# A change to a kernel

A Trainium2 kernel in Tile for eight cores. Each change is traced through the code before it is run; then its result is given, and at the end why.

## The inputs

From the reference program:

~~~python
D_MODEL = 1024
BATCH = 1
SEQ = 2048
DEPTH = 1
N_META = 16
MIX_WIDTH = 2 * D_MODEL
DN_HEAD_DIM = 128
DN_WIDTH = D_MODEL
DN_HEADS = DN_WIDTH // DN_HEAD_DIM
DN_CONV = 4
CHUNK = 64
SC_WIDTH = MIX_WIDTH - DN_WIDTH
SC_CONV = 3
EPS = 1e-6
SPLITS = (
    3 * DN_WIDTH,
    4 * DN_WIDTH,
    4 * DN_WIDTH + DN_HEADS,
    4 * DN_WIDTH + 2 * DN_HEADS,
    4 * DN_WIDTH + 2 * DN_HEADS + SC_WIDTH,
    4 * DN_WIDTH + 2 * DN_HEADS + 2 * SC_WIDTH,
    4 * DN_WIDTH + 2 * DN_HEADS + 3 * SC_WIDTH,
)
IN_COLS = 4 * DN_WIDTH + 2 * DN_HEADS + 4 * SC_WIDTH
kernel_name = "hymba_gdn_shortconv_hybrid"
_drawn_inputs = setup_float32
def setup_float32(seed: int = 0) -> dict:
    key = jax.random.key(0)
    ks = jax.random.split(key, 12)
    x = jax.random.normal(ks[0], (BATCH, SEQ, D_MODEL), jnp.float32)
    meta_tokens = jax.random.normal(ks[1], (N_META, D_MODEL), jnp.float32)
    norm_g = 1.0 + 0.02 * jax.random.normal(ks[2], (DEPTH, D_MODEL), jnp.float32)
    w_in = jax.random.normal(ks[3], (DEPTH, D_MODEL, IN_COLS), jnp.float32) * (D_MODEL ** -0.5)
    dn_conv_w = jax.random.normal(ks[4], (DEPTH, DN_CONV, 3 * DN_WIDTH), jnp.float32) * (DN_CONV ** -0.5)
    dn_A_log = jnp.log(jax.random.uniform(ks[5], (DEPTH, DN_HEADS), jnp.float32, 1.0, 16.0))
    dt = jnp.exp(jax.random.uniform(ks[6], (DEPTH, DN_HEADS), jnp.float32, np.log(1e-3), np.log(1e-1)))
    dn_dt_bias = dt + jnp.log(-jnp.expm1(-dt))
    dn_out_g = 1.0 + 0.02 * jax.random.normal(ks[7], (DEPTH, DN_HEAD_DIM), jnp.float32)
    sc_conv_w = jax.random.normal(ks[8], (DEPTH, SC_CONV, SC_WIDTH), jnp.float32) * (SC_CONV ** -0.5)
    w_out = jax.random.normal(ks[9], (DEPTH, MIX_WIDTH, D_MODEL), jnp.float32) * (MIX_WIDTH ** -0.5)
    final_g = 1.0 + 0.02 * jax.random.normal(ks[10], (D_MODEL,), jnp.float32)
    return {"x": x, "meta_tokens": meta_tokens, "norm_g": norm_g, "w_in": w_in,
            "dn_conv_w": dn_conv_w, "dn_A_log": dn_A_log, "dn_dt_bias": dn_dt_bias,
            "dn_out_g": dn_out_g, "sc_conv_w": sc_conv_w, "w_out": w_out, "final_g": final_g}
def setup_float32(seed=0):
    import zlib
    import numpy as np
    out = dict(_drawn_inputs(seed))
    spreads = {}
    factors = {'meta_tokens': 3.271, 'norm_g': 2.956, 'dn_out_g': 7.781, 'final_g': 2.921}
    for name, (base, spread) in spreads.items():
        noise = np.random.default_rng([zlib.crc32(name.encode()), seed]).standard_normal(out[name].shape)
        drawn = base * np.exp(spread * noise) if base else spread * noise
        out[name] = __import__('jax').numpy.asarray(drawn.astype(out[name].dtype))
    for name, factor in factors.items():
        out[name] = (out[name] * factor).astype(out[name].dtype)
    return out
def setup_inputs():
    return {k: jnp.asarray(v).astype(jnp.bfloat16) for k, v in setup_float32(0).items()}
~~~

## The kernel

This version passes the check below. Parts that the changes do not touch are left out, as marked.

~~~python
import numpy as np
import ml_dtypes
import concourse.bass as bass
from concourse import mybir
from concourse.libnrt import PhysicalAddress, physical_to_logical_core_id
from concourse.replica_groups import get_dma_mask_from_physical
BF = mybir.dt.bfloat16
F32 = mybir.dt.float32
ALU = mybir.AluOpType
ACTF = mybir.ActivationFunctionType
GROUP = [list(range(8))]
D = 1024
NM = 16
NT = 17
POS = NT * 128
EPS = 1e-6
# ... lines 17 to 20 left out
def _consts():
    i = np.arange(128)
    ident = np.eye(128, dtype=np.float32)
    cum = (i[:, None] <= i[None, :]).astype(np.float32)
    strict = np.where(i[None, :] > i[:, None], 0.0, NEG).astype(np.float32)
    incl = np.where(i[None, :] >= i[:, None], 0.0, NEG).astype(np.float32)
    m1t = ((i[None, :] == i[:, None] + 1) & (i[:, None] % 2 == 0)).astype(np.float32)
    lev = []
    for b in LEVELS[:-1]:
        kb, ib = i[:, None] // b, i[None, :] // b
        lev.append(((kb + 1 == ib) & (kb % 2 == 0)).astype(np.float32))
    bf = np.concatenate([ident, strict, incl, m1t] + lev, axis=1)
    return bf.astype(ml_dtypes.bfloat16), cum
# ... lines 34 to 40 stand in the diff
        self.chains.append([prio, 0.0, None, gen])
    def run(self):
        while self.chains:
            ok = []
            for c in self.chains:
                if c[2] is not None and c[2] in self.ev:
                    c[1] = max(c[1], self.ev[c[2]])
                    c[2] = None
                if c[2] is None:
                    ok.append(c)
# ... lines 51 to 58 left out
            except StopIteration:
                self.chains = [d for d in self.chains if d is not c]
                continue
            if r[0] == "wait":
                c[2] = r[1]
            elif r[0] == "sig":
                self.ev[r[1]] = max(self.t, c[1])
            elif r[0] == "bg":
                now = max(self.t, c[1])
                for e, d in r[2]:
                    now = max(now + 0.12, self.eng[e]) + d
                    self.eng[e] = now
# ... lines 71 to 83 left out
def kernel(tc, ins, outs):
    nc = tc.nc
    out = outs[0]
    V, S, P, T = nc.vector, nc.scalar, nc.gpsimd, nc.tensor
    x, w_in, w_out = ins["x"], ins["w_in"], ins["w_out"]
    pid = nc.partition_id()
# ... lines 90 to 99 left out
    ):
        xo = big.tile([128, 2, D], BF, name="xo")
        nc.sync.dma_start(out=xo[:, 0, :], in_=x[0, bass.ds(pid * 128, 128), :])
        C = big.tile([128, cbf.shape[1]], BF, name="C")
# ... lines 104 to 107 left out
        ident = C[:, 0:128]
# ... lines 109 to 115 left out
        wqkv = big.tile([128, 3, 8, 128], BF, name="wqkv", tag="wqkv")
# ... lines 117 to 133 left out
        ones1 = big.tile([128, 1], BF, name="ones1")
        V.memset(ones1[:], 1.0)
        mhalf = big.tile([128, 4], F32, name="mhalf")
        V.memset(mhalf[:], -0.5)
        eb = big.tile([128, 1], F32, name="eb")
        V.memset(eb[:], EPS)
        hm = big.tile([128, 8, 128], BF, name="hm", tag="hm")
# ... lines 141 to 144 left out
        def rsq(a):
            p, n = a.shape
            P.tensor_scalar(a, a, EPS, None, ALU.add)
            P.tensor_tensor(a, a, mhalf[0:p, 0:n], ALU.pow)
        def stats(src, n):
            ss = work.tile([128, 1], F32, name="ss", bufs=3)
            xs = work.tile([128, D], BF, name="xs", tag="xs", bufs=3)
# ... lines 152 to 154 left out
        def scaled(src, n, st):
            xs, ss = st
# ... lines 157 to 162 left out
        def bank(shape, name):
            tag = BT[bank_n[0] % 6]
            bank_n[0] += 1
            return ps.tile(shape, F32, name=name, tag=tag, bufs=2)
        def transp(xs, n, k0, k1):
            pt = bank([128, 4, 128], "pt")
# ... lines 169 to 174 left out
        st0 = stats(xo[:, 0, :], 128)
        st1 = stats(xo[:, 1, :], 128)
        stm = stats(xm[:], NM)
        xs0 = scaled(xo[:, 0, :], 128, st0)
        pp = ps.tile([128, 24], F32, name="pp", tag="s", bufs=1)
        T.matmul(pp[:, 0:8], lhsT=pr[0:8, :], rhs=ident[0:8, 0:8], start=True, stop=True)
        gT = big.tile([128, 8], F32, name="gT")
        V.tensor_copy(gT[:], pp[:, 0:8])
# ... lines 183 to 185 left out
        sp = big.tile([128, 2, NT], F32, name="sp")
        def exchange(dst, src):
            with tc.collective(replica_groups=GROUP, shared_outs=[dst], sems=1) as cc:
                cc.remote_dma_broadcast_einops(dst, src, remote_sem=cc.sems[0], rearrange="R p S c -> S p R c")
                cc.wait_inc(cc.sems[0], 16, acquire=[dst])
        bc = []
        xss = {0: xs0}
        with tc.collective(replica_groups=GROUP, shared_outs=[hx[0][:], hx[1][:]], sems=len(PIECES)) as cc:
            for n, (i, k0, k1) in enumerate(PIECES):
                if i not in xss:
                    xss[i] = scaled(xo[:, i, :], 128, st1)
                pt = transp(xss[i], 128, k0, k1)
                V.tensor_tensor(hmine[i][:, k0:k1, :], pt[:, 0:k1 - k0, :],
                                gT[:, k0:k1].unsqueeze(2).to_broadcast([128, k1 - k0, 128]), ALU.mult)
                cc.remote_dma_broadcast_einops(
                    hx[i][:, :, k0:k1, :].rearrange("p r k t -> p r (k t)"),
                    hmine[i][:, k0:k1, :].rearrange("p k t -> p (k t)"),
                    remote_sem=cc.sems[n], repeat="R p c -> S p R c")
                bc.append(cc.last_trigger)
# ... lines 205 to 210 stand in the diff
        for k in range(8):
            T.matmul(pt[:, k, :], lhsT=xs[:NM, k * 128:(k + 1) * 128], rhs=ident[0:NM, 0:NM], start=True, stop=True)
        V.tensor_tensor(hm[:, :, 112:128], pt[:], gT[:].unsqueeze(2).to_broadcast([128, 8, NM]), ALU.mult)
        pab = ps.tile([128, 3, 16], F32, name="pab", tag="o", bufs=1)
        for i in range(3):
            for k in range(8):
                T.matmul(pab[:, i, :], lhsT=hmine[i][:, k, :] if i < 2 else hm[:, k, :], rhs=wab[:, k, :], start=(k == 0), stop=(k == 7))
        V.tensor_copy(abm[:].rearrange("p s i h -> p i h s"), pab[:].rearrange("p i (h s) -> p i h s", h=2))
        exchange(abr[:].rearrange("p r i h -> p r (i h)"), abm[:].rearrange("p s i h -> p s (i h)"))
        def params():
            pp = ps.tile([128, 24], F32, name="pp2", tag="s", bufs=1)
# ... lines 222 to 227 stand in the diff
            V.tensor_scalar(na[:], na[:], -1.0, None, ALU.mult)
        def late(o, i_, n=2):
            after(nc.sync.dma_start(out=o, in_=i_), bc[n])
        cum = big.tile([128, 128], F32, name="cum")
        late(cum[:], cf32_d[:, :])
        wz = big.tile([128, 8, 128], BF, name="wz")
        late(wz[:], wv[:, :, bass.ds(pid * 128 + 3072, 128)], 4)
        wsc = big.tile([128, 4, 8, 128], BF, name="wsc")
        for s in (1, 2, 0, 3):
            late(wsc[:, s], wv[:, :, bass.ds(pid * 128 + 4112 + s * 1024, 128)], 4)
        late(C[:, 512:], cbf_d[:, 512:], 4)
        wo = big.tile([128, 16, D], BF, name="wo")
        wov = w_out[0].rearrange("(k p) c -> p k c", p=128)
        for n in (2, 3, 0, 1):
            late(wo[:, 4 * n:4 * n + 4, :], wov[:, 4 * n:4 * n + 4, :], 4)
        fg = big.tile([128, D], BF, name="fg")
        late(fg[:], ins["final_g"][:].unsqueeze(0).to_broadcast([128, D]), 4)
        qk = big.tile([128, 2, POS], BF, name="qk")
        vT = big.tile([128, POS], BF, name="vT")
        P.memset(qk[:, :, 0:112], 0.0)
        P.memset(vT[:, 0:112], 0.0)
        pre = [big.tile([128, 3 + NM + 2048], BF, name=f"pre{s}", tag=f"pre{s}") for s in range(3)]
        for s in range(3):
            P.memset(pre[s][:, 0:3], 0.0)
        G = big.tile([128, 2, NT], F32, name="G")
        g = big.tile([128, NT], F32, name="g")
        def gates_g():
            for h, sc, bi in ((0, 1.0, hdf[:, 1:2]), (1, -1.0, 0.0)):
                S.activation(sp[:, h, 0:1], abr[:, 0, 2, h:h + 1], ACTF.Softplus, scale=sc, bias=bi)
                S.activation(sp[:, h, 1:17].rearrange("p (i r) -> p r i", i=2), abr[:, :, 0:2, h], ACTF.Softplus, scale=sc, bias=bi)
            V.tensor_scalar(g[:], sp[:, 0, :], na[:], None, ALU.mult)
        def gates_cum():
            pg = ps.tile([128, 2, NT], F32, name="pg", tag="s", bufs=1)
# ... lines 261 to 267 stand in the diff
            return hx[w // 2][:, 4 * (w % 2):4 * (w % 2) + 4, k, :]
        def gproj(w, wi, dst_ps):
            for k in range(8):
                rhs = hm[:, k, 112:128] if wi == 0 else rhs_of(wi, k)
                T.matmul(dst_ps, lhsT=w[:, k, :], rhs=rhs, start=(k == 0), stop=(k == 7))
                if wi:
                    yield (0.263, ())
            if wi == 0:
                yield (0.2, ())
        def drain(gen):
            for _ in gen:
# ... lines 279 to 295 stand in the diff
                if wi:
# ... lines 297 to 308 stand in the diff
                if not one:
                    lag.remove(one)
        def squares(wi):
            t0, n = span(wi)
            lo, hi = (0, 128) if wi == 0 else (112 + t0, 112 + t0 + n)
# ... lines 314 to 324 stand in the diff
            drain(gproj(wz, wi, pz[:]))
            S.activation(zs[:, 512 * (wi - 1):512 * wi], pz[:], ACTF.Silu)
        pend = []
        pms = {}
        for n, (i, k0, k1) in enumerate(PIECES[:3]):
            if n == 2:
                params()
                pm0 = ps.tile([128, 3, 16], F32, name="pm0", tag="s", bufs=1)
                for s in (2, 1, 0):
                    drain(gproj(wqkv[:, s], 0, pm0[:, s, :]))
            for wi in (1, 2):
                for s in (2, 1, 0):
                    if k0 == 0:
                        pms[wi, s] = bank([128, 512], "pm")
                    for k in range(k0, k1):
                        T.matmul(pms[wi, s][:], lhsT=wqkv[:, s, k, :], rhs=rhs_of(wi, k), start=(k == 0), stop=(k == 7))
        gates_g()
        for s in (2, 1, 0):
            conv(0, s, pm0[:, s, :])
# ... lines 344 to 413 stand in the diff
                pb = fbank("pb")
# ... lines 415 to 482 stand in the diff
            V.tensor_scalar(e[:, 0, :], e[:, 0, :], -0.5 * float(np.log(128.0)), None, ALU.add)
# ... lines 484 to 490 stand in the diff
            S.activation(s2[:], e[:, 1, :], ACTF.Exp)
            V.tensor_scalar(s2[:], s2[:], -1.0, None, ALU.mult)
# ... lines 493 to 508 stand in the diff
            def __init__(self, gi, cs):
                self.gi, self.cs, self.n = gi, cs, len(cs)
                self.np = 0
            def t(self, name):
                return name if self.n > 1 else name + "_0"
            @property
            def b(self):
                return 2 if self.n > 1 else 1
            @property
# ... lines 518 to 521 left out
                return 4 if self.n > 1 else 1
            def ps(self, shape, name):
                if self.n > 1:
                    return ps.tile(shape, F32, name=name, tag="dA" if self.gi % 2 else "dB", bufs=2)
                self.np += 1
                return ps.tile(shape, F32, name=name, tag="so"[self.np % 2], bufs=1)
        def chain(G_):
# ... lines 529 to 564 stand in the diff
                pk = dp([128, 2, 256], "pk")
                for m in range(h, h + m2):
                    c = cs[m]
                    T.matmul(pk[:, m - h, :], lhsT=qk[:, 1, c * 128:(c + 1) * 128], rhs=qk[:, :, c * 128:(c + 1) * 128],
                             start=True, stop=True)
                V.scalar_tensor_tensor(nT[:, h:h + m2, :], pk[:, 0:m2, 128:256], -1.0, D1[:, h:h + m2, :], ALU.mult, ALU.mult)
                V.tensor_tensor(kq[:, h:h + m2, 1, :], pk[:, 0:m2, 0:128], D2[:, h:h + m2, :], ALU.mult)
                yield (0.26, [("D", 0.35), ("D", 0.35)] if h or n == 1 else (), [] if h or n == 1 else [("D", 0.7)])
            nTb = {}
            def mask(b, eng):
                nTb[b] = work.tile([128, n, 128], BF, name="nTb", tag=G_.t("nTb"), bufs=6 if n > 1 else 3)
                eng.tensor_tensor(nTb[b][:], nT[:], levm[b].unsqueeze(1).to_broadcast([128, n, 128]), ALU.mult)
            XX = work.tile([128, 2, n, 128], BF, name="XX", tag=G_.t("XX"), bufs=G_.b)
            V.tensor_tensor(XX[:, 1, 0:n, :], nT[:, 0:n, :], m1t.unsqueeze(1).to_broadcast([128, n, 128]), ALU.mult)
            V.tensor_tensor(XX[:, 1, 0:n, :], XX[:, 1, 0:n, :], ident.unsqueeze(1).to_broadcast([128, n, 128]), ALU.add)
            yield ("bg", f"init{G_.gi}", [("D", 0.34 * f), ("D", 0.34 * f)])
            mask(2, V)
            yield ("bg", f"m{G_.gi}_2", [("D", 0.34 * f)])
            mask(4, V)
            yield ("bg", f"m{G_.gi}_4", [("D", 0.34 * f)])
            mask(8, P)
            yield ("bg", f"m{G_.gi}_8", [("P", 1.1 * f)])
            vn = work.tile([128, n, 2, 128], BF, name="vn", tag=G_.t("vn"), bufs=G_.b)
            for h in range(0, n, 2):
                m2 = min(2, n - h)
                pt = dp([128, 2, 256], "ptk")
                for m in range(h, h + m2):
# ... lines 592 to 599 stand in the diff
            yield ("wait", f"init{G_.gi}")
            px = dp([128, 4, 128], "px")
            for m in range(n):
                T.matmul(px[:, m, :], lhsT=XX[:, 1, m, :], rhs=ident, start=True, stop=True)
            S.copy(XX[:, 0, 0:n, :], px[:, 0:n, :])
            yield (0.26 * f, [("A", 0.48 * f)])
            vX0 = XX[:]
            for b in LEVELS:
                if n == 1 and b >= NM:
                    break
                nb = 64 // b
                Y = yfull[b, G_.gi % 2]
# ... lines 612 to 614 left out
                if b == 64:
                    for m in range(n):
                        T.matmul(py[64:128, m, :], lhsT=nT[0:64, m, 64:128], rhs=XX[0:64, 0, m, 0:64], start=True, stop=True)
                    S.copy(Y[64:128, 0:n, 0:64], py[64:128, 0:n, :])
                else:
                    yield ("wait", f"m{G_.gi}_{b}")
                    for m in range(n):
                        T.matmul(py[:, m, :], lhsT=nTb[b][:, m, :], rhs=vX[:, 0, m, :, 0, :], start=True, stop=True)
                    S.copy(vY[:, 0:n, :, 0, :], py[:, 0:n, :].rearrange("p c (m b) -> p c m b", b=b))
                if n > 1 and b in (4, 8):
                    mask(4 * b, P)
                    yield ("bg", f"m{G_.gi}_{4 * b}", [("P", 1.1 * f)])
                yield (0.14 * f, [("A", 0.33)])
                pz = dp([128, 2, 4, 64], "pz2")
                for m in range(n):
                    T.matmul(pz[:, 1, m, :], lhsT=Y[:, m, :], rhs=vX[:, 1, m, :, 1, :], start=True, stop=True)
                if b == 64:
                    V.tensor_tensor(vX[:, 1, 0:n, 0, 1, :], pz[:, 1, 0:n, :], vX[:, 1, 0:n, 0, 1, :], ALU.add)
                    yield (0.14 * f, [("D", 0.34)])
                    break
                for m in range(n):
                    T.matmul(pz[:, 0, m, :], lhsT=XX[:, 1, m, :], rhs=vY[:, m, :, 0, :], start=True, stop=True)
                a = XX[:]
                both = bass.AP(a.tensor, a.offset, [a.ap[0], [n * 128 + b, 2], [2 * b, n * nb], [1, b]])
                src = pz[:, :, 0:n, :].rearrange("p s c (m b) -> p s (c m) b", b=b)
                V.tensor_tensor(both, src, both, ALU.add)
                yield (0.28 * f, [("D", 0.6)])
            uw = work.tile([128, n, 2, 128], BF, name="uw", tag=G_.t("uw"), bufs=G_.b3)
            at = work.tile([128, n, 128], BF, name="at", tag=G_.t("at"), bufs=G_.b3)
            qe = work.tile([128, n, 128], BF, name="qe", tag=G_.t("qe"), bufs=G_.b3)
            for h in range(0, n, 2):
                m2 = min(2, n - h)
                pu = dp([128, 2, 256], "pu")
                for m in range(h, h + m2):
                    T.matmul(pu[:, m - h, :], lhsT=XX[:, 1, m, :], rhs=vn[:, m, :, :], start=True, stop=True)
                S.copy(uw[:, h:h + m2, :, :], pu[:, 0:m2, :].rearrange("p c (s d) -> p c s d", s=2))
                yield (0.26, [("A", 0.48)] if h or n == 1 else (), [] if h else [("A", 0.48)])
            for h in range(0, n, 2):
                m2 = min(2, n - h)
                pa = dp([128, 2, 256], "pa")
                for m in range(h, h + m2):
                    T.matmul(pa[:, m - h, :], lhsT=uw[:, m, 1, :], rhs=kq[:, m, :, :], start=True, stop=True)
                S.copy(at[:, h:h + m2, :], pa[:, 0:m2, 0:128])
                V.tensor_tensor(qe[:, h:h + m2, :], pa[:, 0:m2, 128:256],
                                qd[:, h * 128:(h + m2) * 128].rearrange("p (c d) -> p c d", d=128), ALU.add)
                yield (0.26, [("A", 0.34)], [("D", 0.34)])
            G_.kq, G_.uw, G_.at, G_.qe = kq, uw, at, qe
            yield ("sig", f"uw{G_.gi}")
        Sbs = {}
# ... lines 664 to 670 stand in the diff
                        T.matmul(pS, lhsT=G_.kq[:, m, 0, :], rhs=G_.uw[:, m, 0, :], start=True, stop=(c == 0))
# ... lines 672 to 684 stand in the diff
                m = m0 + j
# ... lines 686 to 692 stand in the diff
            rsq(so[:, 0:w])
            yield (0, [("P", 0.8)])
            for j in range(w):
                S.activation(og[:, j, :], po[:, j, :], ACTF.Copy, scale=so[:, j:j + 1])
            yield (0, [("A", 0.25 * w)])
            for j in range(w):
                T.matmul(po[:, 2 + j, :], lhsT=og[:, j, :], rhs=ident, start=True, stop=True)
            i, s0 = (c0 - 1) // 8, (c0 - 1) % 8
            V.scalar_tensor_tensor(mixd[i][:, s0:s0 + w, :], po[:, 2:2 + w, :], dog,
# ... lines 702 to 709 stand in the diff
                yield from one
        g0 = Grp(0, [0])
        gs = [Grp(1 + i, list(range(1 + 4 * i, 5 + 4 * i))) for i in range(4)]
        def chain2(a, b):
# ... lines 714 to 729 stand in the diff
~~~

## The check

Each version is built for the chip and then run in the instruction-level simulator with its race detector on. The run must end, and the outputs must be finite and agree with the reference within bounds. A version can fail by a data race, a semaphore race, a deadlock, NaN or inf, wrong values, a read of memory that it has not written, or a refusal by the build. The simulator fills memory that was never written with NaN and refuses most reads of bytes that still belong to an earlier tile. Tile gives a tile its slot at its first write; tiles of one tag take their slots in the order in which the code first writes them, while other ready work may be reordered; a deadlock over slots is found when the kernel is built. The race detector takes semaphore waits and drains, with what follows from them, as order. Queue order serves between TensorE's matmuls and transposes, except in the row-tile case below; on another engine it does not order a compute instruction's write after an earlier compute instruction's read, whatever the distance. It also counts as data races, when nothing orders them, two engines on one PSUM bank and 32-partition quadrant, reads included; two matmuls from different row tiles of one tiling mode into one bank and quadrant; and two Pool instructions in which different Q7 cores both read or both write the same 16 partitions, the cores being counted from each operand's start partition. A wait on an engine's compute instruction covers its earlier compute instructions. Most reads of SBUF or PSUM bytes last written under another tensor's name are refused, padding included.

## Change 1, to the kernel above

~~~diff
--- before.py
+++ after.py
@@ -34,7 +34,7 @@
 class Sched:
     def __init__(self):
         self.t = 0.0
-        self.eng = {"A": 0.0, "D": 0.0, "P": 0.0, "X": 0.0}
+        self.eng = {"A": 3.0, "D": 4.0, "P": 0.0, "X": 0.0}
         self.ev = {}
         self.chains = []
     def add(self, prio, gen):
@@ -205,6 +205,7 @@
             for n, (i, k0, k1) in enumerate(PIECES):
                 cc.wait_inc(cc.sems[n], 16, acquire=[hx[i][:, :, k0:k1, :]])
         prT = big.tile([128, 24], F32, name="prT")
+        prh = big.tile([128, 12], F32, name="prh")
         dog = prT[:, 23:24]
         xs = scaled(xm[:], NM, stm)
         pt = ps.tile([128, 8, NM], F32, name="ptm", tag="s", bufs=1)
@@ -222,6 +223,7 @@
             T.matmul(pp[:], lhsT=pr[:], rhs=ident[0:24, 0:24], start=True, stop=True)
             V.tensor_copy(prT[:, 8:20], pp[:, 8:20])
             V.tensor_scalar(prT[:, 20:23], pp[:, 20:23], 0.5, None, ALU.mult)
+            V.tensor_scalar(prh[:], pp[:, 8:20], 0.5, None, ALU.mult)
             V.tensor_copy(prT[:, 23:24], pp[:, 23:24])
             V.tensor_copy(hdf[:], hd[:])
             S.activation(na[:], hdf[:, 0:1], ACTF.Exp)
@@ -261,7 +263,6 @@
             T.matmul(pg[:, 0, :], lhsT=cum[:], rhs=g[:], start=True, stop=True)
             T.matmul(pg[:, 1, :], lhsT=onesf[:], rhs=g[:], start=True, stop=True)
             V.tensor_copy(G[:], pg[:])
-        pss = ps.tile([128, 2, NT], F32, name="pss", tag="o", bufs=1)
         zs = big.tile([128, 2048], BF, name="zs")
         def rhs_of(wi, k):
             w = wi - 1
@@ -279,17 +280,20 @@
                 pass
         def span(wi):
             return (0, NM) if wi == 0 else (NM + 512 * (wi - 1), 512)
-        taps = lambda s: [prT[:, 8 + 3 * j + s:9 + 3 * j + s] for j in range(4)]
+        def taps(s, wi):
+            src, o = (prT, 8) if wi < 3 else (prh, 0)
+            return [src[:, o + 3 * j + s:o + 1 + 3 * j + s] for j in range(4)]
         lag = []
         def conv(wi, s, pm):
             t0, n = span(wi)
             S.copy(pre[s][:, 3 + t0:3 + t0 + n], pm[:, 0:n])
-            cv = work.tile([128, 512], BF, name="cv", tag="cv", bufs=5)
-            tp = taps(s)
+            cv = work.tile([128, 512], BF, name="cv", tag="cv", bufs=6)
+            tp = taps(s, wi)
             S.activation(cv[:, 0:n], pm[:, 0:n], ACTF.Copy, scale=tp[3])
             if wi:
-                c0 = work.tile([128, 512], BF, name="c0", tag="cv", bufs=5)
+                c0 = work.tile([128, 512], BF, name="c0", tag="cv", bufs=6)
                 P.tensor_tensor(c0[:, 0:n], pre[s][:, t0:t0 + n], tp[0].to_broadcast([128, n]), ALU.mult)
+            dst = (qk[:, s, :] if s < 2 else vT[:])[:, 112 + t0:112 + t0 + n]
             def tap(j):
                 V.scalar_tensor_tensor(cv[:, 0:n], pre[s][:, t0 + j:t0 + j + n], tp[j], cv[:, 0:n], ALU.mult, ALU.add)
             def fin():
@@ -297,12 +301,21 @@
                     V.tensor_tensor(cv[:, 0:n], cv[:, 0:n], c0[:, 0:n], ALU.add)
                 else:
                     tap(0)
-                dst = (qk[:, s, :] if s < 2 else vT[:])[:, 112 + t0:112 + t0 + n]
                 S.activation(dst, cv[:, 0:n], ACTF.Silu)
                 if s == 0:
                     pend.append(squares(wi))
-            lag.append([lambda: tap(2), lambda: tap(1), fin])
+            def fin_add():
+                P.tensor_tensor(cv[:, 0:n], cv[:, 0:n], c0[:, 0:n], ALU.add)
+            def fin_silu():
+                silu_half(dst, cv[:])
+                if s == 0:
+                    pend.append(squares(wi))
+            lag.append([lambda: tap(2), lambda: tap(1)] + ([fin] if wi < 3 else [fin_add, fin_silu]))
             step_conv()
+        def silu_half(dst, src, scale=1.0):
+            th = work.tile([128, 512], F32, name="th", bufs=1)
+            S.activation(th[:], src, ACTF.Tanh, scale=scale)
+            V.scalar_tensor_tensor(dst, th[:], 1.0, src, ALU.add, ALU.mult)
         def step_conv():
             for one in list(lag):
                 one.pop(0)()
@@ -314,11 +327,11 @@
             sqk = work.tile([128, 2, 512], BF, name="sqk", tag="xs", bufs=3)
             V.tensor_tensor(sqk[:, :, 0:hi - lo], qk[:, :, lo:hi], qk[:, :, lo:hi], ALU.mult)
             return sqk, lo, hi
-        def ssq(args):
+        def ssq(args, pss, c_off):
             sqk, lo, hi = args
             for c in range(lo // 128, hi // 128):
                 for s in range(2):
-                    T.matmul(pss[:, s, c:c + 1], lhsT=sqk[:, s, c * 128 - lo:(c + 1) * 128 - lo], rhs=ones1[:],
+                    T.matmul(pss[:, s, c - c_off:c - c_off + 1], lhsT=sqk[:, s, c * 128 - lo:(c + 1) * 128 - lo], rhs=ones1[:],
                              start=True, stop=True)
         def z_window(wi):
             pz = bank([128, 512], "pz")
@@ -344,70 +357,77 @@
         for wi in (1, 2):
             for s in (2, 1, 0):
                 conv(wi, s, pms[wi, s])
-        for wi in (3, 4):
-            for s in (2, 1, 0):
-                pm = bank([128, 512], "pm")
-                drain(gproj(wqkv[:, s], wi, pm[:]))
-                conv(wi, s, pm)
-            if wi == 4:
+        for wi in (1, 2):
+            step_conv()
+            z_window(wi)
+        step_conv()
+        gates_cum()
+        def qkv_chain():
+            for wi in (3, 4):
+                for s in (2, 1, 0):
+                    pm = fbank("pm")
+                    yield from gproj(wqkv[:, s], wi, pm[:])
+                    conv(wi, s, pm)
+                    yield (0, (), [("A", 1.6), ("D", 2.0), ("P", 2.2)])
+            for wi in (3, 4):
+                pz = fbank("pz")
+                yield from gproj(wz, wi, pz[:])
+                silu_half(zs[:, 512 * (wi - 1):512 * wi], pz[:], 0.5)
                 step_conv()
-                step_conv()
-            z_window(2 * wi - 5)
-            if wi == 3:
-                for _ in range(2):
-                    ssq(pend.pop(0))
-                gates_cum()
-            else:
-                ssq(pend.pop(0))
-                ssq(pend.pop(0))
-            z_window(2 * wi - 4)
+                if wi == 4:
+                    step_conv()
+                    step_conv()
+                yield (0, (), [("A", 1.1), ("D", 2.0)])
+            assert not lag and len(pend) == 2
+            yield ("bg", "sqB", [("D", 0.7)])
         mixc = [big.tile([128, 8, 128], BF, name=f"mixc{i}", tag=f"mixc{i}") for i in range(2)]
-        mixall = big.tile([128, 3, 8, 128], BF, name="mixall", tag="wqkv")
-        mixd = [mixall[:, 0], mixall[:, 1]]
+        mixd = []
         mixcr = [big.tile([128, 8, 128], BF, name=f"mixcr{i}", tag=f"hmine{i}") for i in range(2)]
-        mixdr = [big.tile([128, 8, 128], BF, name="mixdr0", tag="hm")[:], mixall[:, 2]]
+        mixdr = []
+        blk = []
         fin = [nc.dram_tensor(f"fin{i}", [8, 128, D], BF) for i in range(2)]
-        blk = tc.collective(replica_groups=GROUP, sems=6, shared_outs=[
-            mixcr[0][:], mixcr[1][:], mixdr[0], mixdr[1], fin[0][:, :, :], fin[1][:, :, :]])
-        cx = blk.__enter__()
-        def exch(k, dst, src):
-            inc = cx.remote_dma_broadcast_einops(dst, src, remote_sem=cx.sems[k], rearrange="R p S c -> S p R c")
-            cx.wait_inc(cx.sems[k], inc, acquire=[dst])
+        def exch(n, dst, src):
+            inc = blk[1].remote_dma_broadcast_einops(dst[:], src[:], remote_sem=blk[1].sems[n], rearrange="R p S c -> S p R c")
+            blk[1].wait_inc(blk[1].sems[n], inc, acquire=[dst[:]])
         def gather(i, of):
-            total = 0
             for arm in tc.SwitchCoreId([mybir.EngineType.Pool], n=256):
                 chip = int(arm) % 128 // 8 * 8
                 me = arm.logical % 8
                 by_rank = {physical_to_logical_core_id(chip + k, arm.node_id_4) % 8: chip + k for k in range(8)}
                 to = PhysicalAddress.from_phys(by_rank[0], node_id=arm.node_id_4)
                 masks = [get_dma_mask_from_physical(by_rank[r], by_rank[0]) for r in range(8)]
-                cx.remote_dma(fin[i][me], of, remote_sem=cx.sems[4 + i], pid=to.pnc, routing_id=to.rid,
+                blk[1].remote_dma(fin[i][me], of, remote_sem=blk[1].sems[4 + i], pid=to.pnc, routing_id=to.rid,
                               dma_engine_mask=masks[me])
                 if me == 0:
-                    cx.wait_inc(cx.sems[4 + i], sum(bin(m).count("1") for m in masks), acquire=[fin[i][:, :, :]])
+                    blk[1].wait_inc(blk[1].sems[4 + i], sum(bin(m).count("1") for m in masks), acquire=[fin[i][:, :, :]])
             with tc.If(pid == 0):
-                nc.sync.dma_start(out=out[0, i * 1024:(i + 1) * 1024, :], in_=fin[i][:, :, :].rearrange("r p c -> (r p) c"))
-        hf = [big.tile([128, D], F32, name=f"hf{i}", tag=f"pre{i + 1}") for i in range(2)]
-        ch = big.tile([128, 2 + NM + 2048], BF, name="ch", tag="pre0")
+                nc.sync.dma_start(out=out[0, 1024 * i:1024 * (i + 1), :], in_=fin[i][:, :, :].rearrange("r p c -> (r p) c"))
         def fbank(name):
             return ps.tile([128, 512], F32, name=name, tag="mm", bufs=2)
         def mixc_at(wi):
             w = wi - 1
             return mixc[w // 2][:, 4 * (w % 2):4 * (w % 2) + 4, :].rearrange("p s t -> p (s t)")
         def sc_chain():
+            ch = big.tile([128, 2 + NM + 2048], BF, name="ch", tag="pre0")
+            mixd.extend(big.tile([128, 8, 128], BF, name=f"mixd{i}", tag=("hm", "pre2")[i]) for i in range(2))
             P.memset(ch[:, 0:2], 0.0)
-            for wi in range(5):
+            mixdr.extend(big.tile([128, 8, 128], BF, name=f"mixdr{i}", tag=("wqkv", "wz")[i]) for i in range(2))
+            blk.append(tc.collective(replica_groups=GROUP, sems=6, shared_outs=[
+                *(m[:] for m in mixcr + mixdr), *(f[:, :, :] for f in fin)]))
+            blk.append(blk[0].__enter__())
+            yield ("sig", "blk")
+            def chb(wi):
                 t0, n = span(wi)
                 pc = fbank("pc")
                 yield from gproj(wsc[:, 1], wi, pc[:, 0:n])
-                scc = work.tile([128, 512], BF, name="scc", tag="cv", bufs=5)
+                scc = work.tile([128, 512], BF, name="scc", tag="cv", bufs=6)
                 S.copy(scc[:, 0:n], pc[:, 0:n])
                 ph = fbank("ph")
                 yield from gproj(wsc[:, 2], wi, ph[:, 0:n])
                 V.tensor_tensor(ch[:, 2 + t0:2 + t0 + n], ph[:, 0:n], scc[:, 0:n], ALU.mult)
                 if wi == 0:
-                    continue
-                y = work.tile([128, 512], BF, name="y", tag="cv", bufs=5)
+                    return
+                y = work.tile([128, 512], BF, name="y", tag="cv", bufs=6)
                 V.tensor_scalar(y[:], ch[:, t0:t0 + n], prT[:, 20:21], None, ALU.mult)
                 for j in range(1, 3):
                     V.scalar_tensor_tensor(y[:], ch[:, t0 + j:t0 + j + n], prT[:, 20 + j:21 + j], y[:], ALU.mult, ALU.add)
@@ -415,68 +435,66 @@
                 yield from gproj(wsc[:, 0], wi, pb[:])
                 V.tensor_tensor(mixc_at(wi), pb[:], y[:], ALU.mult)
                 yield (0, (), [("D", 3.0), ("A", 0.5)])
-            yield ("sig", "schb")
-            for wi in range(1, 5):
-                pz = fbank("pzz")
-                yield from gproj(wsc[:, 3], wi, pz[:])
-                th = work.tile([128, 512], BF, name="th", bufs=1)
-                S.activation(th[:], pz[:], ACTF.Tanh, scale=0.5)
-                V.scalar_tensor_tensor(th[:], th[:], 1.0, pz[:], ALU.add, ALU.mult)
-                P.tensor_tensor(mixc_at(wi), mixc_at(wi), th[:], ALU.mult)
-                yield (0, (), [("D", 0.7), ("A", 0.5), ("P", 1.1)])
-                if wi in (2, 4):
-                    i = wi // 2 - 1
-                    exch(i, mixcr[i][:], mixc[i][:])
-                    if wi == 2:
-                        yield ("sig", "mixcr0")
-            for i in range(2):
-                for q in range(2):
-                    pw = yield from out_half(mixcr[i], 1, q)
-                    V.tensor_tensor(hf[i][:, q * 512:(q + 1) * 512], pw[:], xo[:, i, q * 512:(q + 1) * 512], ALU.add)
-                    yield (0, (), [("D", 0.6)])
-                yield ("sig", f"osc{i}")
-        def out_half(mr, s, q):
-            pw = fbank("pw")
-            for r in range(8):
-                T.matmul(pw[:], lhsT=mr[:, r, :], rhs=wo[:, s * 8 + r, q * 512:(q + 1) * 512],
-                         start=(r == 0), stop=(r == 7))
+            yield from chb(0)
+            for half in range(2):
+                for wi in (1 + 2 * half, 2 + 2 * half):
+                    yield from chb(wi)
+                for wi in (1 + 2 * half, 2 + 2 * half):
+                    pz = fbank("pzz")
+                    yield from gproj(wsc[:, 3], wi, pz[:])
+                    th = work.tile([128, 512], F32, name="th", bufs=1)
+                    S.activation(th[:], pz[:], ACTF.Tanh, scale=0.5)
+                    V.scalar_tensor_tensor(th[:], th[:], 1.0, pz[:], ALU.add, ALU.mult)
+                    P.tensor_tensor(mixc_at(wi), mixc_at(wi), th[:], ALU.mult)
+                    yield (0, (), [("D", 0.7), ("A", 0.5), ("P", 1.1)])
+                exch(half, mixcr[half], mixc[half])
+        def out_chain(i):
+            yield ("wait", f"mixd{i}")
+            hg = big.tile([128, D], F32, name=f"hg{i}", tag="pre1")
+            ss = work.tile([128, 2], F32, name="ss2", bufs=3)
+            of = work.tile([128, D], BF, name="of", tag="xs", bufs=3)
+            for q in range(2):
+                cols = slice(q * 512, (q + 1) * 512)
+                pw = fbank("pw")
+                T.matmul(pw[:], lhsT=ident, rhs=xo[:, i, cols], start=True, stop=False)
                 yield (0.263, ())
-            return pw
-        def out_chain():
-            for i in range(2):
-                yield ("wait", f"osc{i}")
-                yield ("wait", f"mixd{i}")
-                yield (0, [("X", 3.0)])
-                h = hf[i]
-                for q in range(2):
-                    pw = yield from out_half(mixdr[i], 0, q)
-                    V.tensor_tensor(h[:, q * 512:(q + 1) * 512], pw[:], h[:, q * 512:(q + 1) * 512], ALU.add)
-                    yield (0, (), [("D", 0.6)])
-                ss = work.tile([128, 1], F32, name="ss", bufs=3)
-                of = work.tile([128, D], BF, name="of", tag="xs", bufs=3)
-                S.activation(of[:], h[:], ACTF.Square, scale=1.0 / 32, accum_out=ss[:])
-                yield (0, [("D", 0.6), ("A", 1.1)])
-                rsq(ss[:])
-                yield (0, [("P", 0.8)])
-                V.scalar_tensor_tensor(of[:], h[:], ss[:], fg[:], ALU.mult, ALU.mult)
-                gather(i, of[:])
-                yield (0, (), [("D", 1.2)])
+                for r in range(16):
+                    mr = mixcr[i] if r < 8 else mixdr[i]
+                    T.matmul(pw[:], lhsT=mr[:, r % 8, :], rhs=wo[:, (r + 8) % 16, cols], start=False, stop=(r == 15))
+                    yield (0.263, ())
+                S.activation(of[:, cols], pw[:], ACTF.Square, scale=1.0 / 32, accum_out=ss[:, q:q + 1])
+                V.tensor_tensor(hg[:, cols], pw[:], fg[:, cols], ALU.mult)
+                yield (0, (), [("A", 0.57), ("D", 0.6)])
+            a = ss[:, 0:1]
+            P.tensor_scalar(a, a, ss[:, 1:2], EPS, ALU.add, ALU.add)
+            P.tensor_tensor(a, a, mhalf[:, 0:1], ALU.pow)
+            V.tensor_scalar(of[:, 0:512], hg[:, 0:512], a, None, ALU.mult)
+            S.activation(of[:, 512:], hg[:, 512:], ACTF.Copy, scale=a)
+            gather(i, of[:])
         gd = {}
-        def gates_chain():
-            def sm(name, shape=(128, NT)):
-                gd[name] = big.tile(list(shape), F32, name=name)
-                return gd[name]
-            lnr = sm("lnr", (128, 2, NT))
-            yield (0, [("X", 2.5)])
+        def gates_chain(h):
+            c0, c1 = (0, 9) if h == 0 else (9, NT)
+            n = c1 - c0
+            gd[h] = {}
+            def sm(name, shape=None, dt=F32):
+                gd[h][name] = big.tile(shape or [128, n], dt, name=f"{name}{h}")
+                return gd[h][name]
+            lnr = sm("lnr", [128, 2, n])
+            if h == 0:
+                yield (0, [("X", 2.5)])
+                pss = ps.tile([128, 2, n], F32, name="pssA", tag="o", bufs=1)
+            else:
+                yield ("wait", "sqB")
+                pss = fbank("pssB")[:, 0:2 * n].rearrange("p (s c) -> p s c", s=2)
             while pend:
-                ssq(pend.pop(0))
-            S.activation(lnr[:], pss[:], ACTF.Ln, bias=eb[:])
-            Gc, Gt = G[:, 0, :], G[:, 1, :]
-            e = sm("e", (128, 2, NT))
-            ehl = gd["ehl"] = big.tile([128, 2, 2, NT], BF, name="ehl")
+                ssq(pend.pop(0), pss, c0)
+            S.activation(lnr[:], pss[:, :, :], ACTF.Ln, bias=eb[:])
+            Gc, Gt, spb = G[:, 0, c0:c1], G[:, 1, c0:c1], sp[:, 1, c0:c1]
+            e = sm("e", [128, 2, n])
+            ehl = sm("ehl", [128, 2, 2, n], BF)
             b1 = sm("b1")
             gb = sm("gb")
-            V.tensor_tensor(gb[:], Gc, sp[:, 1, :], ALU.subtract)
+            V.tensor_tensor(gb[:], Gc, spb, ALU.subtract)
             V.scalar_tensor_tensor(e[:, 1, :], lnr[:, 1, :], -0.5, gb[:], ALU.mult, ALU.add)
             V.scalar_tensor_tensor(b1[:], lnr[:, 1, :], -0.5, Gc, ALU.mult, ALU.subtract)
             V.scalar_tensor_tensor(e[:, 0, :], lnr[:, 0, :], -0.5, Gc, ALU.mult, ALU.add)
@@ -484,7 +502,12 @@
             V.tensor_copy(ehl[:, 0], e[:])
             V.tensor_tensor(ehl[:, 1], e[:], ehl[:, 0], ALU.subtract)
             yield (0.2, [("A", 1.6), ("D", 0.9)])
-            yield ("sig", "gates")
+            pt = ps.tile([4 * n, 128], F32, name="pet", tag="s", bufs=1)
+            T.matmul(pt[:], lhsT=ehl[:].rearrange("p t s c -> p (t s c)"), rhs=ident, start=True, stop=True)
+            eT = sm("eT", [4 * n, 128], BF)
+            V.tensor_copy(eT[:], pt[:])
+            yield (0.1, [("D", 0.3)])
+            yield ("sig", f"gates{h}")
             tmp = sm("tmp")
             V.tensor_tensor(tmp[:], Gt, b1[:], ALU.add)
             s2 = sm("s2")
@@ -493,16 +516,23 @@
             skd = sm("skd")
             S.activation(skd[:], tmp[:], ACTF.Exp)
             beta = sm("beta")
-            S.activation(beta[:], sp[:, 1, :], ACTF.Exp, scale=-1.0)
+            S.activation(beta[:], spb, ACTF.Exp, scale=-1.0)
             gl = sm("gl")
             S.activation(gl[:], Gt, ACTF.Exp)
             yield (0, (), [("A", 0.4)])
+        sel = []
+        for n in (9, 8):
+            sel.append(big.tile([4 * n, 2 * n], BF, name=f"sel{n}"))
+            V.tensor_tensor(sel[-1][:], ident[0:4 * n, 0:2 * n], ident[0:4 * n, 2 * n:4 * n], ALU.add)
         yfull = {}
         for b in LEVELS:
             for par in range(2):
                 yt = big.tile([128, 4, 128], BF, name=f"yf{b}_{par}")
                 P.memset(yt[:], 0.0)
                 yfull[b, par] = yt
+                if b == 64:
+                    yfull[b, 1] = yt
+                    break
         Sf = big.tile([128, 128], F32, name="Sf")
         V.memset(Sf[:], 0.0)
         class Grp:
@@ -529,36 +559,36 @@
             cs, n, dp = G_.cs, G_.n, G_.ps
             p0, p1, W = cs[0] * 128, (cs[-1] + 1) * 128, n * 128
             f = n / 4
-            yield ("wait", "gates")
-            ehl, b1, skd, s2, beta = gd["ehl"], gd["b1"], gd["skd"], gd["s2"], gd["beta"]
+            gh = int(G_.gi > 2)
+            yield ("wait", f"gates{gh}")
+            eT, b1, skd, s2, beta = (gd[gh][k] for k in ("eT", "b1", "skd", "s2", "beta"))
+            co, nh = (0, 9) if gh == 0 else (9, 8)
             pe1 = dp([128, 4, 128], "pe1")
             T.matmul(pe1[:, 0:n, :], lhsT=ident, rhs=strict.unsqueeze(1).to_broadcast([128, n, 128]), start=True, stop=False,
                      skip_group_check=True)
             for m, c in enumerate(cs):
-                for t in range(2):
-                    T.matmul(pe1[:, m, :], lhsT=ehl[:, t, 1, c:c + 1].to_broadcast([128, 128]), rhs=ident,
-                             start=False, stop=(t == 1), skip_group_check=True)
+                T.matmul(pe1[:, m, :], lhsT=sel[gh][:, nh + c - co:nh + c - co + 1].to_broadcast([4 * nh, 128]), rhs=eT[:],
+                         start=False, stop=True, skip_group_check=True)
             D1 = work.tile([128, n, 128], BF, name="D1", tag=G_.t("D1"), bufs=G_.b)
             for m, c in enumerate(cs):
-                S.activation(D1[:, m, :], pe1[:, m, :], ACTF.Exp, bias=b1[:, c:c + 1])
-            yield (0.8 * f, (), [("A", 1.0 * f)])
+                S.activation(D1[:, m, :], pe1[:, m, :], ACTF.Exp, bias=b1[:, c - co:c - co + 1])
+            yield (0.53 * f, (), [("A", 1.0 * f)])
             pe2 = dp([128, 4, 128], "pe2")
             for m, c in enumerate(cs):
-                for t in range(2):
-                    T.matmul(pe2[:, m, :], lhsT=ehl[:, t, 0, c:c + 1].to_broadcast([128, 128]), rhs=ident,
-                             start=(m == 0 and t == 0), stop=(t == 1), skip_group_check=True)
+                T.matmul(pe2[:, m, :], lhsT=sel[gh][:, c - co:c - co + 1].to_broadcast([4 * nh, 128]), rhs=eT[:],
+                         start=(m == 0), stop=True, skip_group_check=True)
             F = work.tile([128, W], BF, name="F", tag=G_.t("F"), bufs=G_.b3)
             S.activation(F[:, 0:W], pe2[:, 0:n, :].rearrange("p c t -> p (c t)"), ACTF.Exp)
             qd = F
             P.tensor_tensor(qd[:, 0:W], qk[:, 0, p0:p1], F[:, 0:W], ALU.mult)
-            yield (0.53 * f, [("A", 0.48 * f)], [("P", 1.1 * f)])
+            yield (0.26 * f, [("A", 0.48 * f)], [("P", 1.1 * f)])
             nT = work.tile([128, n, 128], BF, name="nT", tag=G_.t("nT"), bufs=G_.b)
             kq = work.tile([128, n, 2, 128], BF, name="kq", tag=G_.t("kq"), bufs=G_.b4)
             T.matmul(pe2[:, 0:n, :], lhsT=ident, rhs=incl.unsqueeze(1).to_broadcast([128, n, 128]), start=False, stop=True,
                      skip_group_check=True)
             D2 = work.tile([128, n, 128], BF, name="D2", tag=G_.t("D2"), bufs=G_.b)
             for m, c in enumerate(cs):
-                S.activation(D2[:, m, :], pe2[:, m, :], ACTF.Exp, bias=b1[:, c:c + 1])
+                S.activation(D2[:, m, :], pe2[:, m, :], ACTF.Exp, bias=b1[:, c - co:c - co + 1])
             yield (0.26 * f, [("A", 1.0 * f)])
             for h in range(0, n, 2):
                 m2 = min(2, n - h)
@@ -592,8 +622,8 @@
                     c = cs[m]
                     T.matmul(pt[:, m - h, 0:128], lhsT=qk[:, 1, c * 128:(c + 1) * 128], rhs=ident, start=True, stop=True)
                     T.matmul(pt[:, m - h, 128:256], lhsT=vT[:, c * 128:(c + 1) * 128], rhs=ident, start=True, stop=True)
-                    S.activation(vn[:, m, 0, :], pt[:, m - h, 128:256], ACTF.Copy, scale=beta[:, c:c + 1])
-                c = cs[h]
+                    S.activation(vn[:, m, 0, :], pt[:, m - h, 128:256], ACTF.Copy, scale=beta[:, c - co:c - co + 1])
+                c = cs[h] - co
                 V.tensor_tensor(vn[:, h:h + m2, 1, :], pt[:, 0:m2, 0:128], s2[:, c:c + m2].unsqueeze(2).to_broadcast([128, m2, 128]), ALU.mult)
                 V.tensor_tensor(kq[:, h:h + m2, 0, :], pt[:, 0:m2, 0:128], skd[:, c:c + m2].unsqueeze(2).to_broadcast([128, m2, 128]), ALU.mult)
                 yield (0.26, (), [("A", 0.5), ("D", 0.7)])
@@ -664,7 +694,7 @@
         def scan_chain(groups):
             for G_ in groups:
                 yield ("wait", f"uw{G_.gi}")
-                gl = gd["gl"]
+                gl, co = (gd[0]["gl"], 0) if G_.gi < 3 else (gd[1]["gl"], 9)
                 for m, c in enumerate(G_.cs):
                     if c < NT - 1:
                         pS = ps.tile([128, 128], F32, name="pS", tag="so"[c % 2] if c > 8 else "s", bufs=1)[:]
@@ -672,13 +702,15 @@
                         if c > 0:
                             T.matmul(pS, lhsT=G_.at[:, m, :], rhs=Sbs[c][:], start=False, stop=True)
                         Sb = work.tile([128, 128], BF, name="Sb", bufs=8)
-                        V.scalar_tensor_tensor(Sb[:], Sf[:], gl[:, c:c + 1], pS, ALU.mult, ALU.add)
-                        V.scalar_tensor_tensor(Sf[:], Sf[:], gl[:, c:c + 1], pS, ALU.mult, ALU.add)
+                        V.scalar_tensor_tensor(Sb[:], Sf[:], gl[:, c - co:c - co + 1], pS, ALU.mult, ALU.add)
+                        V.scalar_tensor_tensor(Sf[:], Sf[:], gl[:, c - co:c - co + 1], pS, ALU.mult, ALU.add)
                         Sbs[c + 1] = Sb
                         yield (0.13, [("D", 0.27)], [("D", 0.27)])
                     yield ("sig", f"S{c}")
+        left = [8, 8]
         def o_unit(G_, m0, w, tag, bufs):
             c0 = G_.cs[m0]
+            yield ("wait", "blk")
             yield ("wait", f"S{c0 + w - 2}")
             po = ps.tile([128, 4, 128], F32, name="po", tag=tag, bufs=bufs)
             for j in range(w):
@@ -686,7 +718,7 @@
                 T.matmul(po[:, j, :], lhsT=G_.kq[:, m, 1, :], rhs=G_.uw[:, m, 0, :], start=True, stop=False)
                 T.matmul(po[:, j, :], lhsT=G_.qe[:, m, :], rhs=Sbs[c0 + j][:], start=False, stop=True)
             so = work.tile([128, 2], F32, name="so", bufs=4)
-            og = work.tile([128, 2, 128], BF, name="og", bufs=3)
+            og = work.tile([128, 2, 128], BF, name="og", bufs=2)
             for j in range(w):
                 S.activation(og[:, j, :], po[:, j, :], ACTF.Square, scale=float(128 ** -0.5), accum_out=so[:, j:j + 1])
             yield (0.13 * w, [("A", 0.25 * w)])
@@ -702,8 +734,10 @@
                                    zs[:, (c0 - 1) * 128:(c0 - 1 + w) * 128].rearrange("p (c t) -> p c t", t=128),
                                    ALU.mult, ALU.mult)
             yield (0.07 * w, [("D", 0.2 * w)])
-            if s0 + w == 8:
+            left[i] -= w
+            if left[i] == 0:
                 exch(2 + i, mixdr[i], mixd[i])
+                yield (0, [("X", 4.0)])
                 yield ("sig", f"mixd{i}")
         def seq(*chains):
             for one in chains:
@@ -714,16 +748,16 @@
             yield from chain(a)
             yield from chain(b)
         sched = Sched()
-        sched.add(0, gates_chain())
+        sched.add(0, gates_chain(0))
+        sched.add(0, gates_chain(1))
         sched.add(1, scan_chain([g0] + gs))
         sched.add(2, seq(*(o_unit(o, m0, 2, "o", 1) for o in gs[0:2] for m0 in (0, 2))))
-        for m0, w, gi, tag in ((0, 2, 2, "dA"), (2, 2, 2, "dA"), (0, 2, 3, "dB"), (2, 1, 3, "dB"), (3, 1, 3, "mm")):
+        for m0, w, gi, tag in ((0, 2, 2, "dA"), (2, 2, 2, "dA"), (0, 2, 3, "dB"), (2, 1, 3, "dB"), (3, 1, 3, "dA")):
             sched.add(2.1, o_unit(gs[gi], m0, w, tag, 2))
         sched.add(3, chain2(gs[0], gs[2]))
         sched.add(4, chain2(gs[1], gs[3]))
         sched.add(3.5, chain(g0))
-        sched.add(5, out_chain())
-        sched.add(6, sc_chain())
+        sched.add(6, seq(qkv_chain(), sc_chain(), out_chain(0), out_chain(1)))
         sched.run()
-        blk.__exit__(None, None, None)
+        blk[0].__exit__(None, None, None)
         ms.__exit__(None, None, None)
~~~

### Trace

**Step 1. Inventory, in diff order.**
- `Sched.eng` start times; these only shape emission order.
- New `prh` [128,12] F32, half of the conv taps, written in `params()`.
- `pss` (tag "o") leaves the preamble; `ssq` takes `pss, c_off`.
- `taps(s, wi)` picks `prT` or `prh`; tag "cv" goes from 5 to 6 slots; `fin` splits into `fin_add` (Pool) and `fin_silu` for wi 3 and 4.
- New `silu_half`, with `th` [128,512] F32, bufs=1.
- Windows 3 and 4 of q/k/v and of z move into `qkv_chain`, on tag "mm".
- `mixd` moves to tags hm/pre2, `mixdr` to wqkv/wz; the collective opens inside `sc_chain`, with a "blk" signal.
- `sc_chain` is reordered by halves; `out_chain(i)` accumulates xo, mixcr and mixdr in one PSUM group; `hg` takes tag pre1.
- `gates_chain(h)` runs in halves of 9 and 8 chunks, with `pet`, `eT` and `sel`.
- - `yfull[64]` is shared by both parities; `chain` and `scan_chain` use offsets; `left` counts finished chunks.

**Step 2. Conv windows 3 and 4.** Does the halving keep silu? `prh` column 3j+s is 0.5·pp[8+3j+s], and `prT` holds the same columns at 8+3j+s. All four taps are halved, so cv = u = x/2. `silu_half(dst, cv[:])` computes tanh(u), then `V.scalar_tensor_tensor(dst, th[:], 1.0, src, ALU.add, ALU.mult)` = (1+tanh u)·u. Since sigmoid(x) = (1+tanh(x/2))/2, this equals x·sigmoid(x). Correct for q, k and v. `prh` is written in `params()`, called at n == 2, before any use.

**Step 3. The lag list and tag "cv".** Could slots block? After conv(2,0) come three further `step_conv()` calls, and an entry needs at most two more, so lag is empty before `qkv_chain`. For wi ≥ 3, at conv number k the slots hold cv and c0 of k-1, k-2 and k-3. `fin_add` of k-3 was emitted at conv k-1, so c0 of k-3 is free for cv_k. c0_k then needs cv of k-3, released by `fin_silu` of k-3, which is emitted later but sits on A and D; its only Pool input is already emitted. No cycle. In the z part the steps number 1 + 3; the last entry has three left after its own step, so `assert not lag` holds.

**Step 4. The z gate of windows 3 and 4.** The call is `silu_half(zs[:, 512 * (wi - 1):512 * wi], pz[:], 0.5)`. What lands in zs? th = tanh(0.5·z), then dst = (th + 1)·src with src = `pz[:]`, the unhalved z. So zs = z·(1+tanh(z/2)) = 2·z·sigmoid(z). At z = 2: th = 0.762, zs = 3.52, while silu(2) = 1.76. Windows 1 and 2 still use `z_window`, with `ACTF.Silu` on the same `wz`, giving 1.76.

**Step 5. Is the 2 cancelled anywhere?** For wi 3 and 4 the columns are 1024:2048, read for chunks 9 to 16, i = 1. The consumer multiplies `po` by `dog` and by zs. `dog = prT[:, 23:24]` is a plain copy of pp[:,23:24], common to both halves. `wz` is loaded unscaled, and the unscaled Silu of windows 1 and 2 relies on that. `wo` is shared by both values of i, and `out_chain` adds `mixdr[i]` with no factor. The short-conv gate uses the same tanh form, but `prT[:, 20:23]` carries 0.5 there; nothing similar touches the z path. The RMS normalisation acts on o before zs, so it does not absorb the factor either. mixd[1] is therefore twice its value.

**Step 6. Size at the output.** dn_out_g is about 7.8 and z has a spread near 3 (norm_g is about 3), so the delta part of h is roughly 10 per element. The short-conv part, a product of three projections of spread 3 with a gate, is a few tens, and x is about 1. Doubling the delta part moves rows 1024 to 2047 by a quarter or so of their rms in a different direction, which the final norm cannot remove. The bounds are not printed, but this is far above bf16 rounding.

**Step 7. Gates.** Half 0 consumes pend of wi 0, 1 and 2: chunks 0, 1–4 and 5–8, n = 9. Half 1 waits for "sqB" and takes chunks 9–16, c_off 9. `pet` row order is (t s c), so `sel` column s·n+c sums rows s·n+c and 2n+s·n+c, the high and low bf16 parts: exactly the former pair of matmuls. K is 36 or 32, always from partition 0, so no second row tile appears. In `pe2` only m == 0 has start; the other columns' bits are cleared and overwrite, then incl accumulates, consistent with the Trainium skill's PSUM page on `first_mm` clearing a whole bank per quadrant.

**Step 8. Offsets.** gi 0, 1 and 2 cover chunks 0 to 8 and gi 3 and 4 cover 9 to 16; `gh = int(G_.gi > 2)` and scan's `G_.gi < 3` agree. `left`: 2+2+2+2 for i = 0, 2+2+2+1+1 for i = 1; each reaches 0 once.

**Step 9. Reused tags.** wqkv and wz are last read in `qkv_chain`, before the collective opens in `sc_chain`, since `seq` orders them. pre0 and pre2 likewise end there; `hg` needs 4096 bytes against pre1's 4134. hm is still read by `chb(0)` after "blk", while an `o_unit` may write mixd0. Could that corrupt hm? Tile holds mixd0's first write until hm's last reader, and those matmuls do not need mixd0, so neither corruption nor a cycle follows from the printed lines. `o_unit` cannot index an empty `mixd`, because of `yield ("wait", "blk")`.

**Step 10. Output tail and operands.** `ss2` gets two half sums, and Pool adds `ss[:,1:2]` and EPS: all SBUF operands. `silu_half` reads pz from PSUM as its only PSUM input, as the VectorE rule requires. `fin_add` is SBUF only. `th` grows by 1 KiB and one cv slot by 1 KiB, against mixall's 6 KiB and one yf tile removed.

**Step 11. Weighing.** Slot pressure on hm, cv and Sb is only a possible trouble, and none of it closed into a cycle. The doubled z gate of chunks 9 to 16 is certain on every schedule, finite and uncompensated. The forecast is a run that ends with wrong values in the second half of the rows.

Verdict before the run: it gives wrong values (chance of passing: 4 in 100).

### Result

The version deadlocked.

~~~text
concourse.bass_interp.DeadlockException: Deadlock detected!
Tile og_2045 (needed by I-2046, InstActivation from kernel.py::723) is waiting for a slot of tag 'og' (without tag= or offset=, a tile's tag is its name) of pool 'work' (bufs=2); all of that tag's slots are held by og_2012, og_2029.
If the tiles on a line above must be live at the same time, raise bufs= for their tag or give some of them another tag.
Core 0, ins I-2049, InstActivation from kernel.py::728 deadlocked waiting for instruction I-2046, InstActivation from kernel.py::723 to start in instruction I-2049
Core 0, ins I-2050, InstActivation from kernel.py::728 deadlocked waiting for instruction I-2049, InstActivation from kernel.py::728 to start in instruction I-2050
Core 0, ins I-2052, InstTensorScalarPtr from kernel.py::147 deadlocked waiting for instruction I-2046, InstActivation from kernel.py::723 to complete in instruction I-2052
Core 0, ins I-2053, InstTensorTensor from kernel.py::148 deadlocked waiting for instruction I-2052, InstTensorScalarPtr from kernel.py::147 to complete in instruction I-2053
Core 0, ins I-2056, InstMatmult from kernel.py::731 deadlocked waiting for instruction I-2049, InstActivation from kernel.py::728 to complete in instruction I-2056
Core 0, ins I-2056, InstMatmult from kernel.py::731 deadlocked waiting for instruction I-2050, InstActivation from kernel.py::728 to complete in instruction I-2056
Core 0, ins I-2057, InstMatmult from kernel.py::731 deadlocked waiting for instruction I-2056, InstMatmult from kernel.py::731 to start in instruction I-2057
Core 0, ins I-2058, InstTensorScalarPtr from kernel.py::733 de
~~~

## Trying a fix

Tag `og` has two slots, held by og_2012 and og_2029; the `Square` at 723 (I-2046) needs a third. The `Copy` pair at 728 (I-2049, I-2050) stands behind it on ScalarE, and the transposing matmuls at 731 (I-2056, I-2057), which end an older unit's use of `og`, wait for that pair. The message is cut at 733. Five separately added `o_unit` chains can pass `Square` before any reaches 731; `bufs=2` set this off. Either a third slot or a bound on open units would cure this. One `seq` bounds them to one, plus one from the priority-2 sequence, costs no SBUF, and keeps three units off the two `dA` slots. Steps 4 and 5 are also right: `silu_half` doubles `zs` of windows 3 and 4, so it must be halved.

~~~diff
--- before.py
+++ after.py
@@ -374,4 +374,5 @@
                 yield from gproj(wz, wi, pz[:])
                 silu_half(zs[:, 512 * (wi - 1):512 * wi], pz[:], 0.5)
+                V.tensor_scalar(zs[:, 512 * (wi - 1):512 * wi], zs[:, 512 * (wi - 1):512 * wi], 0.5, None, ALU.mult)
                 step_conv()
                 if wi == 4:
@@ -753,6 +754,6 @@
         sched.add(1, scan_chain([g0] + gs))
         sched.add(2, seq(*(o_unit(o, m0, 2, "o", 1) for o in gs[0:2] for m0 in (0, 2))))
-        for m0, w, gi, tag in ((0, 2, 2, "dA"), (2, 2, 2, "dA"), (0, 2, 3, "dB"), (2, 1, 3, "dB"), (3, 1, 3, "dA")):
-            sched.add(2.1, o_unit(gs[gi], m0, w, tag, 2))
+        sched.add(2.1, seq(*(o_unit(gs[gi], m0, w, tag, 2) for m0, w, gi, tag in (
+            (0, 2, 2, "dA"), (2, 2, 2, "dA"), (0, 2, 3, "dB"), (2, 1, 3, "dB"), (3, 1, 3, "dA")))))
         sched.add(3, chain2(gs[0], gs[2]))
         sched.add(4, chain2(gs[1], gs[3]))
~~~

At most two units now lie between `Square` and their transposes, so two `og` slots suffice on every emission order. Halving a bf16 value is exact, which restores silu for columns 1024 to 2047. No tile grows. The last units start later, so up to eight `Sb` tiles, 9 to 16, may be alive, which the eight slots just hold. The remaining risk is a fault behind this one, in the reused tags `hm` and `mm`. Chance of passing: 66 in 100.

The patched version passed the check.

The run confirms that the version builds and ends with values within bounds; it was not run on a chip. It does not show that the halving of `zs` was needed, since no run tested that hunk alone. The slot fault is cured: of the five units added at 2.1, the next now emits its code only when the one before has emitted all of its own, while the priority-2 sequence is still interleaved with them.

## Why change 1 failed

The rule that decides the case is in the message: a first write waits for a slot, and inside a manual schedule that lists the engine, as it lists ScalarE here, later work on the same engine waits behind it. The Trainium skill's PSUM page gives ScalarE a strict FIFO; in the build it is the manual schedule that keeps the written order. Before the change `og` had three slots, though nothing in `o_unit` itself limited the units in flight to three. Change 1 also holds every unit at `yield ("wait", "blk")` until `sc_chain` opens the collective, so more of them can become ready together.

The doubled gate has its own rule: z·(1 + tanh(z/2)) is twice silu(z), so the source, the result or another factor of the same product needs a factor of 0.5.

On a chip. The build stops while the instructions are being ordered, so no program exists and nothing reaches a chip.

The trace in hindsight. No step visited `og`. Step 1 inventoried the changed slot counts but missed `bufs=3` becoming `bufs=2`. Step 11 listed slot pressure on "hm, cv and Sb" only, and its forecast of a run that ends was false. Counting the generators that can stand between Square and the transposes, the `seq` plus the five that `sched.add(2.1, ...)` adds, against two slots would have raised the question.

Steps 4 and 5 hold: `zs` of windows 3 and 4 was doubled, and the patched version halves it. The build stopped earlier, so the doubled values were never compared with the reference. Whether they exceed the bounds, as step 6 estimated, was not run.

Step 10 credited the removal of mixall's 6 KiB. `mixall` had `tag="wqkv"`, so it shared that slot, and wqkv is itself 6 KiB per partition; its removal freed nothing.

To carry over. When a change lowers `bufs` for a tile used inside interleaved generators, count the instances that can stand between first write and last read. Then check whether the step that frees a slot, or work that it waits for, sits behind the next first write on an engine whose order is fixed, as by the manual schedule here.
